# A change to a kernel

A Trainium2 kernel in Tile. Each change is traced through the code before it is run; then its result is given, and at the end why.

## The reference

~~~python
import numpy as np
def setup_inputs():
    B, C, H, W = 8, 64, 256, 256
    return {"x": np.random.randn(B, C, H, W).astype(np.float32)}
def reference(x):
    B, C, H, W = x.shape
    pH, pW = 8, 8
    oH, oW = H // pH, W // pW
    x_r = x.reshape(B, C, oH, pH, oW, pW)
    pooled = x_r.max(axis=(3, 5))
    upsampled = np.repeat(np.repeat(pooled, pH, axis=2), pW, axis=3)
    return (x - upsampled).astype(np.float32)
import numpy as _np_drawn
_drawn = setup_inputs
def setup_inputs():
    _np_drawn.random.seed(95305849)
    return _drawn()
~~~

## The kernel

This version passes the check below.

~~~python
from contextlib import ExitStack
import concourse.bass as bass
import concourse.tile as tile
from concourse import bass_utils, mybir
from concourse._compat import with_exitstack
F32 = mybir.dt.float32
ROW = 2048
CHUNKS = [2] + [6] * 20 + [2, 2, 1, 1]
@with_exitstack
def kernel_body(
    ctx: ExitStack,
    tc: tile.TileContext,
    x: bass.AP,
    out: bass.AP,
):
    nc = tc.nc
    P = nc.NUM_PARTITIONS
    B, C, H, W = x.shape
    pH = pW = 8
    oW = W // pW
    x_rows = x.rearrange("b c (oh ph) w -> (b c oh) (ph w)", ph=pH)
    out_rows = out.rearrange("b c (oh ph) w -> (b c oh) (ph w)", ph=pH)
    assert sum(CHUNKS) * P == x_rows.shape[0]
    big = max(CHUNKS)
    data = ctx.enter_context(tc.tile_pool(name="data", bufs=4))
    small = ctx.enter_context(tc.tile_pool(name="small", bufs=4))
    at = 0
    for R in CHUNKS:
        src = x_rows[at : at + P * R].rearrange("(p r) d -> p (r d)", r=R)
        dst = out_rows[at : at + P * R].rearrange("(p r) d -> p (r d)", r=R)
        at += P * R
        dat = data.tile([P, big * ROW], F32, name="dat")[:, : R * ROW]
        pooled = small.tile([P, big * oW], F32, name="pooled")[:, : R * oW]
        nc.sync.dma_start(out=dat, in_=src)
        wins = dat.rearrange("p (r ph ow pw) -> p r ph ow pw", r=R, ph=pH, ow=oW)
        tops = pooled.rearrange("p (r ow) -> p r ow", r=R)
        if R == 1:
            nc.vector.tensor_reduce(
                out=tops[:, 0],
                in_=wins[:, 0].rearrange("p ph ow pw -> p ow ph pw"),
                axis=mybir.AxisListType.XY,
                op=mybir.AluOpType.max,
            )
        else:
            nc.vector.tensor_reduce(
                out=tops,
                in_=wins.rearrange("p r ph ow pw -> p r ow ph pw"),
                axis=mybir.AxisListType.XY,
                op=mybir.AluOpType.max,
            )
        for r in range(R):
            nc.vector.tensor_tensor(
                out=wins[:, r],
                in0=wins[:, r],
                in1=tops[:, r].unsqueeze(1).unsqueeze(3).to_broadcast([P, pH, oW, pW]),
                op=mybir.AluOpType.subtract,
            )
        nc.scalar.dma_start(out=dst, in_=dat)
_INS = ['x']
_OUTS = [((8, 64, 256, 256), 'float32')]
def kernel(**inputs):
    import numpy as _np
    import concourse.bacc as _bacc
    import concourse.tile as _tile
    from concourse import mybir as _mybir
    from concourse.bass_utils import run_bass_kernel_spmd as _run
    nc = _bacc.Bacc("TRN2", target_bir_lowering=False, num_devices=1)
    arrays, args = {}, []
    for name in _INS:
        a = _np.ascontiguousarray(inputs[name])
        if a.dtype.kind in "iu":
            a = a.astype(_np.int64)
        arrays[f"in_{name}_dram"] = a
        args.append(nc.dram_tensor(f"in_{name}_dram", a.shape, _mybir.dt.from_np(a.dtype), kind="ExternalInput").ap())
    for i, (shape, dtype) in enumerate(_OUTS):
        dt = _mybir.dt.from_np(_np.dtype(dtype))
        args.append(nc.dram_tensor(f"out_{i}_dram", shape, dt, kind="ExternalOutput").ap())
    with _tile.TileContext(nc) as tc:
        kernel_body(tc, *args)
    r = _run(nc, [arrays], core_ids=[0])
    got = tuple(r.results[0][f"out_{i}_dram"] for i in range(len(_OUTS)))
    return got[0]
~~~

## The check

Each version is built for the chip and then run in the instruction-level simulator with its race detector on. The run must end, and the outputs must be finite and agree with the reference within bounds. A version can fail by a data race, a semaphore race, a deadlock, NaN or inf, wrong values, a read of memory that it has not written, or a refusal by the build. The simulator fills memory that was never written with NaN and refuses most reads of bytes that still belong to an earlier tile. Tile gives a tile its slot at its first write; tiles of one tag take their slots in the order in which the code first writes them, while other ready work may be reordered; a deadlock over slots is found when the kernel is built.

## Change 1, to the kernel above

~~~diff
--- before.py
+++ after.py
@@ -5,7 +5,11 @@
 from concourse._compat import with_exitstack
 F32 = mybir.dt.float32
 ROW = 2048
-CHUNKS = [2] + [6] * 20 + [2, 2, 1, 1]
+HEAD = [[2, 2]]
+SIZE = 4
+ROUNDS = 5
+TAIL = [2, 1, 1]
+SLOTS = 6
 @with_exitstack
 def kernel_body(
     ctx: ExitStack,
@@ -18,44 +22,96 @@
     B, C, H, W = x.shape
     pH = pW = 8
     oW = W // pW
+    HEADS = len(HEAD)
     x_rows = x.rearrange("b c (oh ph) w -> (b c oh) (ph w)", ph=pH)
     out_rows = out.rearrange("b c (oh ph) w -> (b c oh) (ph w)", ph=pH)
-    assert sum(CHUNKS) * P == x_rows.shape[0]
-    big = max(CHUNKS)
-    data = ctx.enter_context(tc.tile_pool(name="data", bufs=4))
-    small = ctx.enter_context(tc.tile_pool(name="small", bufs=4))
-    at = 0
-    for R in CHUNKS:
-        src = x_rows[at : at + P * R].rearrange("(p r) d -> p (r d)", r=R)
-        dst = out_rows[at : at + P * R].rearrange("(p r) d -> p (r d)", r=R)
-        at += P * R
-        dat = data.tile([P, big * ROW], F32, name="dat")[:, : R * ROW]
-        pooled = small.tile([P, big * oW], F32, name="pooled")[:, : R * oW]
-        nc.sync.dma_start(out=dat, in_=src)
-        wins = dat.rearrange("p (r ph ow pw) -> p r ph ow pw", r=R, ph=pH, ow=oW)
-        tops = pooled.rearrange("p (r ow) -> p r ow", r=R)
-        if R == 1:
-            nc.vector.tensor_reduce(
-                out=tops[:, 0],
-                in_=wins[:, 0].rearrange("p ph ow pw -> p ow ph pw"),
-                axis=mybir.AxisListType.XY,
-                op=mybir.AluOpType.max,
-            )
-        else:
-            nc.vector.tensor_reduce(
-                out=tops,
-                in_=wins.rearrange("p r ph ow pw -> p r ow ph pw"),
-                axis=mybir.AxisListType.XY,
-                op=mybir.AluOpType.max,
-            )
+    sizes = [sum(h) for h in HEAD] + [SIZE] * (ROUNDS * SLOTS) + [sum(TAIL)]
+    assert sum(sizes) * P == x_rows.shape[0] and max(sizes) == SIZE
+    starts = [P * sum(sizes[:i]) for i in range(len(sizes))]
+    data = ctx.enter_context(tc.tile_pool(name="data", bufs=1))
+    dats = [data.tile([P, SIZE * ROW], F32, name=f"dat{i}") for i in range(SLOTS)]
+    tops = [data.tile([P, SIZE * oW], F32, name=f"tops{i}") for i in range(SLOTS)]
+    pieces = sum(len(h) for h in HEAD)
+    first = [tc.alloc_semaphore(f"first{i}") for i in range(pieces)]
+    loaded = [tc.alloc_semaphore(f"loaded{i}") for i in range(SLOTS)]
+    stored = [tc.alloc_semaphore(f"stored{i}") for i in range(SLOTS)]
+    reduced = tc.alloc_semaphore("reduced")
+    ready = tc.alloc_semaphore("ready")
+    def dram(rows, i):
+        n = sizes[i]
+        return rows[starts[i] : starts[i] + P * n].rearrange("(p r) d -> p (r d)", r=n)
+    def cuts(parts):
+        lo = 0
+        for R in parts:
+            yield lo, R
+            lo += R
+    def take(sem, n):
+        nc.vector.wait_ge(sem, n).then_inc(sem, -n)
+    def pool_and_subtract(slot, lo, R, wait):
+        part = dats[slot][:, lo * ROW : (lo + R) * ROW]
+        wins = part.rearrange("p (r ph ow pw) -> p r ph ow pw", r=R, ph=pH, ow=oW)
+        maxs = tops[slot][:, lo * oW : (lo + R) * oW].rearrange("p (r ow) -> p r ow", r=R)
+        if wait is not None:
+            take(wait, 16)
+        nc.vector.tensor_reduce(
+            out=maxs if R > 1 else maxs[:, 0],
+            in_=(
+                wins.rearrange("p r ph ow pw -> p r ow ph pw")
+                if R > 1
+                else wins[:, 0].rearrange("p ph ow pw -> p ow ph pw")
+            ),
+            axis=mybir.AxisListType.XY,
+            op=mybir.AluOpType.max,
+        ).then_inc(reduced, 1)
+        take(reduced, 1)
         for r in range(R):
-            nc.vector.tensor_tensor(
+            sub = nc.vector.tensor_tensor(
                 out=wins[:, r],
                 in0=wins[:, r],
-                in1=tops[:, r].unsqueeze(1).unsqueeze(3).to_broadcast([P, pH, oW, pW]),
+                in1=maxs[:, r].unsqueeze(1).unsqueeze(3).to_broadcast([P, pH, oW, pW]),
                 op=mybir.AluOpType.subtract,
             )
-        nc.scalar.dma_start(out=dst, in_=dat)
+        sub.then_inc(ready, 1)
+    last = len(sizes) - 1
+    with tc.tile_critical(no_gpsimd_drain=True):
+        landed = [0] * SLOTS
+        k = 0
+        for i in range(len(sizes)):
+            slot = i % SLOTS
+            if landed[slot]:
+                nc.sync.wait_ge(stored[slot], 16 * landed[slot])
+            parts = HEAD[i] if i < HEADS else [sizes[i]]
+            for lo, R in cuts(parts):
+                part = slice(lo * ROW, (lo + R) * ROW)
+                nc.sync.dma_start(out=dats[slot][:, part], in_=dram(x_rows, i)[:, part]).then_inc(
+                    first[k] if i < HEADS else loaded[slot], 16
+                )
+                k += 1
+            landed[slot] += len(TAIL) if i == last else len(parts)
+        done = 0
+        for i in range(len(sizes)):
+            slot = i % SLOTS
+            for lo, R in cuts(HEAD[i] if i < HEADS else TAIL if i == last else [SIZE]):
+                part = slice(lo * ROW, (lo + R) * ROW)
+                done += 1
+                nc.scalar.wait_ge(ready, done)
+                nc.scalar.dma_start(
+                    out=dram(out_rows, i)[:, part], in_=dats[slot][:, part]
+                ).then_inc(stored[slot], 16)
+        k = 0
+        for i in range(HEADS):
+            for lo, R in cuts(HEAD[i]):
+                pool_and_subtract(i, lo, R, first[k])
+                k += 1
+        with nc.vector.Fori(0, ROUNDS):
+            for j in range(SLOTS):
+                slot = (HEADS + j) % SLOTS
+                pool_and_subtract(slot, 0, SIZE, loaded[slot])
+        for lo, R in cuts(TAIL):
+            pool_and_subtract(last % SLOTS, lo, R, loaded[last % SLOTS] if lo == 0 else None)
+        for n in range(SLOTS):
+            slot = (last + 1 + n) % SLOTS
+            nc.sync.wait_ge(stored[slot], 16 * landed[slot])
 _INS = ['x']
 _OUTS = [((8, 64, 256, 256), 'float32')]
 def kernel(**inputs):
~~~

### Trace

1. The diff, hunk by hunk.
- Hunk 1: `CHUNKS` is replaced by `HEAD = [[2, 2]]`, `SIZE = 4`, `ROUNDS = 5`, `TAIL = [2, 1, 1]`, `SLOTS = 6`.
- Hunk 2, allocation: one pool `data` with `bufs=1`, six tiles `dat0..5` of [128, 8192] fp32 and six `tops0..5` of [128, 128]; semaphores `first0..1`, `loaded0..5`, `stored0..5`, `reduced`, `ready`.
- Hunk 2, helpers: `dram`, `cuts`, `take` (a wait with a decrement), `pool_and_subtract`.
- Hunk 2, body: one `tile_critical` holding the sync loads, the scalar stores, the vector work with `nc.vector.Fori(0, ROUNDS)`, and final sync waits. Tile's automatic semaphores for load, reduce, subtract, store and slot reuse all go with the old loop.

2. Sizes. `sizes` = [4] + [4]×30 + [4]: 32 chunks, sum 128. `x_rows` has 8×64×32 = 16384 rows = 128×128, so the assert holds. `starts[i]` = 512·i, `last` = 31, `last % SLOTS` = 1.

3. Space. Each `dat` takes 8192×4 = 32768 B per partition, six take 196608 B. Each `tops` takes 512 B, six take 3072 B. The total is 199680 B = 195 KiB. The Trainium skill, SBUF — State Buffer, gives about 208 KiB usable, which leaves 13 KiB. Even a 4 KiB pad for each `tops` would be counted over 128 partitions, so the tiles fit. Fifteen semaphores plus one per kind is 2+6+6+2 = 16 in all.

4. Sync queue. i=0: slot 0, two loads of columns 0:4096 and 4096:8192, onto `first[0]` and `first[1]`; `landed[0]` = 2. i=1..5: one load each onto `loaded[1..5]`, no wait, `landed` = 1. i=6: slot 0 waits `stored[0] >= 32`, then `landed[0]` = 3. i=7: waits `stored[1] >= 16`. i=12: waits `stored[0] >= 48`. i=30: slot 0 waits 16×6 = 96, then `landed[0]` = 7. i=31: slot 1 has held chunks 1, 7, 13, 19, 25, so it waits 80; `parts` = [4] is one load; `landed[1]` = 5+3 = 8.

5. Store counts against those waits. Slot 0 stores: chunk 0 twice, chunks 6, 12, 18, 24, 30 once, 7×16 = 112. Slot 1: five single stores plus three tail stores, 128. Slots 2..5: chunks up to 26..29, five each, 80. The final loop visits slots (32+n)%6 = 2, 3, 4, 5, 0, 1 and waits 80, 80, 80, 80, 112, 128. All are reachable, and every output DMA is awaited.

6. Can a `stored` wait be met by the wrong DMA? The Trainium skill, DMA: Bandwidth & Descriptors, warns that two DMAs in flight on one semaphore can fill a partial count. The two head stores share `stored[0]`, but the only wait on them is 32, the full sum. The three tail stores share `stored[1]`, awaited only at 128. Every other store on a slot needs its load first, and that load sits behind the previous full count, so no later store can contribute early.

7. Vector order against chunk order. Head: slot 0, (lo, R) = (0, 2) on `first[0]`, (2, 2) on `first[1]`. Loop body: slots 1, 2, 3, 4, 5, 0. Trip 0 handles chunks 1..6, trip 2 chunks 13..18, trip 4 chunks 25..30; chunk i%6 gives 1, 2, 3, 4, 5, 0 each time. Tail: slot 1, (0, 2), (2, 1), (3, 1). The body uses no loop index, so all addresses are static.

8. `ready` counts. Increments: 2 + 30 + 3 = 35. Scalar waits `done` = 1..35 in the same order: 1 and 2 for the head parts, i+2 for chunk i, 33..35 for the tail. The increment is attached to the last `sub`. The vector queue is strict FIFO, so count `done` is reached by the last subtract of exactly that part, and the earlier subtracts of the part ran ahead of it on that engine. The store reads only `part`, the columns just subtracted.

9. `take(loaded[slot], 16)`: can the decrement meet the next load's increments? The value goes 0 → 16 by the load, then `wait_ge(sem, n).then_inc(sem, -n)` returns it to 0. The next load on that slot comes after `stored[slot]`, which follows the store, `ready`, the subtract, and so the take in vector program order. HWDGE writes 16−k early, but with 128 partitions k is 16, and only one load per `loaded` semaphore is ever in flight. The wait at 16 therefore means the whole load.

10. `take(reduced, 1)`: the reduce increments on completion, and the next vector instruction waits and decrements. The Trainium skill, VectorE: DVE Perf Modes, says a same-engine read after write needs a semaphore; this line supplies it for `maxs`. Could the next reduce increment before the decrement, giving 2 or a stale 1? The next reduce is issued after the take on the same sequencer, so the value alternates 0, 1, 0, also across the back edge. Whether the builder accepts a negative `then_inc` on a wait, `Fori` on one engine, and `no_gpsimd_drain` is not among the printed lines.

11. Reduce reads `wins`, subtract overwrites `wins` in place. The take on `reduced` lies between them, so the read has finished first. Subtracts for different r write disjoint 2048-column rows and need no order among themselves.

12. Reuse of `tops[slot]`. The reduce of chunk i+6 writes bytes read by the subtracts of chunk i. Chain: last subtract → `ready` → scalar wait → store → `stored` → sync wait → load → `loaded` → take → reduce. For the head, chunk 6 waits on both stores (32), covering columns 0:64 and 64:128. Chunk 31 follows chunk 25 through the wait at 80.

13. Tail with `wait` None. One load fills all 8192 columns of `dat1`, taken at lo=0. Parts (2, 1) and (3, 1) read columns 4096:6144 and 6144:8192, after that take in program order. They write `tops1` columns 64:96 and 96:128, disjoint from 0:64. The store of part 0 reads 0:4096 while later subtracts write beyond 4096: no shared bytes. The same holds for the head, where the second load writes 4096:8192 during work on 0:4096.

14. First writes and operands. Every `dat` part is loaded before its reduce, every `maxs` range is reduced before its subtract. All operands are fp32 in SBUF from partition 0. With R=4 the reduce input has four free dims (r, ow, ph, pw), fitting a 4-D pattern; R=1 drops r. Each DRAM row of 2048 holds 8 image rows, and `dram` uses identical views for source and destination.

15. Deadlock. Sync loads chunks 0..5 without waiting; vector needs only those; scalar needs only `ready`; chunk 6's load needs chunk 0's stores, which depend on nothing later. Each later trip repeats this with lag six, so no cycle forms.

16. Weighing. Counts, coverage, space and orderings all close on printed lines. The riskiest new access is the reload of `dats[slot]` with its decremented `loaded` semaphore inside the loop, closed by `nc.sync.wait_ge(stored[slot], 16 * landed[slot])`. Residual risk is a semaphore-race report on `take` or on the multi-subtract `ready` signal. The forecast is a pass.

Verdict before the run: it passes the check (chance of passing: 70 in 100).

### Result

The version passed the check.

## Why change 1 passed

A near version failed with a semaphore race:

~~~text
SemaphoreRace: DVE (I-208) waits for semaphore $114 reduced >= 1 but is not ordered after DVE (I-204) (decremented it to 0), which can make it false again: on hardware the wait may pass before that, after it, or never.
~~~

From that version to this one:

~~~diff
--- before.py
+++ after.py
@@ -46,10 +46,12 @@
             yield lo, R
             lo += R
-    def pool_and_subtract(slot, lo, R, wait, taken):
+    def take(sem, n):
+        nc.vector.wait_ge(sem, n).then_inc(sem, -n)
+    def pool_and_subtract(slot, lo, R, wait):
         part = dats[slot][:, lo * ROW : (lo + R) * ROW]
         wins = part.rearrange("p (r ph ow pw) -> p r ph ow pw", r=R, ph=pH, ow=oW)
         maxs = tops[slot][:, lo * oW : (lo + R) * oW].rearrange("p (r ow) -> p r ow", r=R)
         if wait is not None:
-            nc.vector.wait_ge(wait, 16)
+            take(wait, 16)
         nc.vector.tensor_reduce(
             out=maxs if R > 1 else maxs[:, 0],
@@ -62,5 +64,5 @@
             op=mybir.AluOpType.max,
         ).then_inc(reduced, 1)
-        nc.vector.wait_ge(reduced, 1)
+        take(reduced, 1)
         for r in range(R):
             sub = nc.vector.tensor_tensor(
@@ -70,11 +72,5 @@
                 op=mybir.AluOpType.subtract,
             )
-            if r == 0 and R > 1:
-                sub.then_inc(reduced, -1)
-            elif r == 1 and r < R - 1 and taken is not None:
-                sub.then_inc(taken, -16)
         sub.then_inc(ready, 1)
-        if R == 1:
-            nc.vector.sem_inc(reduced, -1)
     last = len(sizes) - 1
     with tc.tile_critical(no_gpsimd_drain=True):
@@ -106,12 +102,12 @@
         for i in range(HEADS):
             for lo, R in cuts(HEAD[i]):
-                pool_and_subtract(i, lo, R, first[k], None)
+                pool_and_subtract(i, lo, R, first[k])
                 k += 1
         with nc.vector.Fori(0, ROUNDS):
             for j in range(SLOTS):
                 slot = (HEADS + j) % SLOTS
-                pool_and_subtract(slot, 0, SIZE, loaded[slot], loaded[slot])
+                pool_and_subtract(slot, 0, SIZE, loaded[slot])
         for lo, R in cuts(TAIL):
-            pool_and_subtract(last % SLOTS, lo, R, loaded[last % SLOTS] if lo == 0 else None, None)
+            pool_and_subtract(last % SLOTS, lo, R, loaded[last % SLOTS] if lo == 0 else None)
         for n in range(SLOTS):
             slot = (last + 1 + n) % SLOTS
~~~

The weakest place is `reduced`, one semaphore reused 35 times (2 head parts, 30 loop chunks, 3 tail parts) with the same wait, `>= 1`. The rule comes from the message: a wait must be ordered after any earlier decrement that can make it false again.

The near version decremented with `sub.then_inc(reduced, -1)` on the `r == 0` subtract. The Trainium skill, PSUM — Partial Sum Buffer, says an update attached to an engine instruction fires at completion, while a sequencer instruction only needs earlier work dispatched. So the next `nc.vector.wait_ge(reduced, 1)` could still see the previous 1. I-204 is likely that subtract in the first head part and I-208 the wait in the second: the second subtract, the wait on `first[1]` and the reduce fill the three ids between. A stale pass would let subtracts read `maxs` before the reduce has written it (not run on a chip).

Here `nc.vector.wait_ge(sem, n).then_inc(sem, -n)` puts the decrement on the wait itself. The Trainium skill, VectorE: DVE Perf Modes, lists a wait among the instructions the sequencer handles alone, so `reduced` is likely back at 0 before the next reduce is issued, and only that reduce's completion can raise it. `take(wait, 16)` gives `loaded` the same treatment. The simulator accepted this order; that settles nothing about the chip.

The trace in hindsight. Step 10 decided it: the next reduce follows the take on the same sequencer, so `reduced` alternates 0, 1, 0. Step 3 is false in "Fifteen semaphores plus one per kind"; the count is 2+6+6+1+1 = 16. Step 3's padding remark was a guess: with each `tops` padded to 4 KiB on every partition the twelve tiles would total 221184 B, above the about 208 KiB usable; the build placed them. Step 10 left a negative `then_inc`, `Fori` and `no_gpsimd_drain` to unprinted lines; the build accepted them. Step 8 took completion order from queue order; the run raised no race there, which settles both doubts of step 16 for the simulator only. Step 16 ranked the reload riskiest, while the near version broke on `reduced`.

To carry over. When hand-written code reuses a semaphore by decrementing it, find which instruction carries the decrement and check that it is ordered before the next wait on that semaphore. A decrement attached to a compute instruction fires at its completion, and standing earlier in the same engine's program did not order it before the wait.
